# A change to a kernel

A Trainium2 kernel in raw Bass. Each change is traced through the code before it is run; then its result is given, and at the end why.

## The inputs

From the reference program:

~~~python
D_MODEL = 1024
BATCH = 1
SEQ = 1024
DEPTH = 1
CHUNK = 64
HEAD_DIM = 64
ATT_HEADS = (D_MODEL // 2) // HEAD_DIM
ATT_KV_HEADS = ATT_HEADS // 4
ATT_GROUP = ATT_HEADS // ATT_KV_HEADS
WINDOW = 128
WINDOW_CHUNKS = WINDOW // CHUNK
RWKV_HEADS = (D_MODEL // 2) // HEAD_DIM
ATT_WIDTH = ATT_HEADS * HEAD_DIM
KV_WIDTH = ATT_KV_HEADS * HEAD_DIM
RWKV_WIDTH = RWKV_HEADS * HEAD_DIM
MIX_WIDTH = ATT_WIDTH + RWKV_WIDTH
DECAY_LORA = 64
AAA_LORA = 64
GATE_LORA = 128
ATT_PROJ = ATT_WIDTH + 2 * KV_WIDTH
RWKV_PROJ = 3 * RWKV_WIDTH + DECAY_LORA + AAA_LORA + GATE_LORA
IN_PROJ = ATT_PROJ + RWKV_PROJ
ATT_SPLITS = [ATT_WIDTH, ATT_WIDTH + KV_WIDTH]
RWKV_SPLITS = [RWKV_WIDTH, 2 * RWKV_WIDTH, 3 * RWKV_WIDTH,
               3 * RWKV_WIDTH + DECAY_LORA, 3 * RWKV_WIDTH + DECAY_LORA + AAA_LORA]
D_FF = 2816
CONV_WIDTH = 3
NORM_EPS = 1e-6
GN_EPS = HEAD_DIM * 1e-5
kernel_name = "hymba_swa_sink_rwkv7_convglu_sandwich"
_drawn_inputs = setup_inputs
def setup_inputs(seed: int = 0) -> dict:
    key = jax.random.key(seed)
    ks = jax.random.split(key, 24)
    L = DEPTH
    nrm = lambda k, shape, scale: jax.random.normal(k, shape, jnp.float32) * scale
    gain = lambda k, n: 1.0 + nrm(k, (L, n), 0.02)
    return {
        "x": nrm(ks[0], (BATCH, SEQ, D_MODEL), 1.0),
        "norm_mix_pre": gain(ks[1], D_MODEL),
        "w_in": nrm(ks[2], (L, D_MODEL, IN_PROJ), D_MODEL ** -0.5),
        "attn_sinks": nrm(ks[3], (L, ATT_HEADS), 0.5),
        "rwkv_mu": jax.random.uniform(ks[4], (L, RWKV_PROJ), jnp.float32, 0.0, 1.0),
        "rwkv_w0": jax.random.uniform(ks[5], (L, RWKV_WIDTH), jnp.float32, -5.0, 1.0),
        "rwkv_w_w2": nrm(ks[6], (L, DECAY_LORA, RWKV_WIDTH), DECAY_LORA ** -0.5),
        "rwkv_a0": nrm(ks[7], (L, RWKV_WIDTH), 0.1),
        "rwkv_w_a2": nrm(ks[8], (L, AAA_LORA, RWKV_WIDTH), AAA_LORA ** -0.5),
        "rwkv_w_g2": nrm(ks[9], (L, GATE_LORA, RWKV_WIDTH), GATE_LORA ** -0.5),
        "rwkv_k_k": 0.85 + nrm(ks[10], (L, RWKV_WIDTH), 0.05),
        "rwkv_k_a": 1.0 + nrm(ks[11], (L, RWKV_WIDTH), 0.05),
        "rwkv_r_k": nrm(ks[12], (L, RWKV_HEADS, HEAD_DIM), 0.1),
        "rwkv_ln_w": gain(ks[13], RWKV_WIDTH),
        "rwkv_ln_b": nrm(ks[14], (L, RWKV_WIDTH), 0.01),
        "w_out": nrm(ks[15], (L, MIX_WIDTH, D_MODEL), MIX_WIDTH ** -0.5),
        "norm_mix_post": gain(ks[16], D_MODEL),
        "norm_ffn_pre": gain(ks[17], D_MODEL),
        "ffn_w_up": nrm(ks[18], (L, D_MODEL, 2 * D_FF), D_MODEL ** -0.5),
        "ffn_conv_w": nrm(ks[19], (L, CONV_WIDTH, 2 * D_FF), CONV_WIDTH ** -0.5),
        "ffn_conv_b": nrm(ks[20], (L, 2 * D_FF), 0.01),
        "ffn_w_down": nrm(ks[21], (L, D_FF, D_MODEL), D_FF ** -0.5),
        "norm_ffn_post": gain(ks[22], D_MODEL),
    }
def setup_inputs(seed=0):
    import zlib
    import numpy as np
    out = dict(_drawn_inputs(seed))
    spreads = {}
    factors = {'attn_sinks': 3.284,
     'rwkv_ln_w': 3.805,
     'rwkv_ln_b': 7.996,
     'norm_mix_post': 3.477,
     'norm_ffn_pre': 3.439,
     'ffn_conv_b': 6.858,
     'norm_ffn_post': 4.904}
    for name, (base, spread) in spreads.items():
        noise = np.random.default_rng([zlib.crc32(name.encode()), seed]).standard_normal(out[name].shape)
        drawn = base * np.exp(spread * noise) if base else spread * noise
        out[name] = __import__('jax').numpy.asarray(drawn.astype(out[name].dtype))
    for name, factor in factors.items():
        out[name] = (out[name] * factor).astype(out[name].dtype)
    return out
~~~

## The kernel

This version passes the check below. Parts that the changes do not touch are left out, as marked.

~~~python
from contextlib import ExitStack
import numpy as np
import concourse.bass as bass
from concourse import mybir
P = 128
D, SEQ, HALF, FF = 1024, 1024, 512, 2816
HALVES, NT = SEQ // HALF, HALF // P
KT = D // P
CH, HD, HEADS, NP = 64, 64, 8, 4
PJ = FF // P
WIN = 3 * CH
LEVELS = (1, 2, 4, 8, 16, 32)
RAWS, SPLITS = 4, 2
DECAY = float(np.exp(-0.5))
EPS, GN_EPS = 1e-6, HD * 1e-5
ATT = 768
HID = 1e30
F32, F32R = mybir.dt.float32, mybir.dt.float32r
# ... lines 19 to 24 stand in the diff
        self.sem, self.names, self.base, self.times, self.at = sem, names, base, times, 0
    def after(self, name, it=0):
        return self.base + self.names.index(name) + 1 + it * len(self.names)
    def end(self):
        return self.base + len(self.names) * self.times
    def step(self, name):
        assert self.names[self.at % len(self.names)] == name, (self.names[self.at % len(self.names)], name)
        self.at += 1
        return 1
def norm_steps():
    pe = [f"tr{i}_{b}" for i in range(NT) for b in range(2)]
# ... lines 36 to 62 stand in the diff
    units = [f"u{u}" for u in range(20)]
    shift = [f"{k}{n}" for n in range(4) for k in "bdsc"]
    both = [f"{k}{n}" for n in range(4) for k in "se"]
    first = ["s0", "s1"]
    phases = {
# ... lines 68 to 70 left out
        "q": (units[:4] + ["ss", "vt"] + [f"{k}{p}" for p in range(NP) for k in "wa"] + [f"bc{p}" for p in range(NP)],
# ... lines 72 to 74 left out
              + [f"{k}{p}" for p in range(NP) for k in ("kn", "b")],
# ... lines 76 to 89 stand in the diff
        "fnorm": (npe, nact, nvec, [], 1),
# ... lines 91 to 99 left out
    base = dict(pe=0, act=0, vec=4, pool=3)
# ... lines 101 to 107 left out
    halves = []
    for hf in range(HALVES):
        half = {}
        for name, row in phases.items():
            if name == "norm" and hf:
                row = early["norm"]
# ... lines 114 to 122 left out
def build(nc, a, out):
    with ExitStack() as ctx:
        def sem(name):
            return ctx.enter_context(nc.semaphore(name))
        lo_end = (nc.sbuf_base + 31) // 32 * 32
        cursor = [lo_end]
        def sb(name, shape, dt=F32, at=None):
            size = int(np.prod(shape[1:])) * 4
            where = cursor[0] if at is None else at
            t = nc.alloc_sbuf_tensor_at("s_" + name, list(shape), dt, offset=where)
            if at is None:
                cursor[0] = where + (size + 31) // 32 * 32
            return t
        bank = [ctx.enter_context(nc.psum_tensor(f"bank{b}", [P, 512], F32)) for b in range(8)]
# ... lines 137 to 146 left out
        kT = sb("kT", [P, P + HALF])
        vA = sb("vA", [P, NT + 1, P])
# ... lines 149 to 155 stand in the diff
        wlo = [sb(f"wlo{n}", [P, D], F32R) for n in range(SPLITS)]
        xhi_at = cursor[0]
        xhi = sb("xhi", [P, KT, HALF], F32R)
        xlo = sb("xlo", [P, KT, HALF], F32R)
# ... lines 160 to 166 left out
        rows_y, rows_a, bv = rkv[:, 0], rkv[:, 2], qT
        sg = sb("sg", [P, HALF])
# ... lines 169 to 171 left out
        chunks = sb("chunks", [P, 512])
        lora = sb("lora", [P, 512])
        wg2 = sb("wg2", [P, 512])
        mid = cursor[0]
# ... lines 176 to 182 left out
        sq = [sb(f"sq{p}", [P, HALF]) for p in range(NP)]
        endB = cursor[0]
        cursor[0] = xhi_at
# ... lines 186 to 191 left out
        cursor[0] = ring_at
        AN, BT, KTl, RT, Vst, KP, BP, RKp = (sb(n, [P, 512]) for n in ("AN", "BT", "KTl", "RT", "Vst", "KP", "BP", "RKp"))
        G, MKA, MRB, MRK = (sb(n, [P, 2, NP, P]) for n in ("G", "MKA", "MRB", "MRK"))
        assert cursor[0] <= xhi_at
        cursor[0] = mid
        At, Kt, Bt, Vt = (sb(n, [P, 512]) for n in ("At", "Kt", "Bt", "Vt"))
# ... lines 198 to 203 stand in the diff
        glo = sb("glo", [P, PJ, HALF], F32R)
# ... lines 205 to 207 left out
        cc = [[sb(f"cc{n}{m}", [P, HALF]) for m in range(2)] for n in range(2)]
# ... lines 209 to 218 stand in the diff
        xr, fo = (nc.alloc_sbuf_tensor_at(f"s_{n}", [P, NT, D], F32, offset=fo_at) for n in ("xr", "fo"))
        assert max(endB, endD, endF, cursor[0]) <= nc.sbuf_usable_end
# ... lines 221 to 236 stand in the diff
                self.steps, self.it = halves[hf][ph]["vec"], it
                self.step = self.steps.step
            def after(self, name):
                return self.steps.after(name, self.it)
        def begin(e, hf, phase, me):
            steps = halves[hf][phase]
            if hf or phase != "norm":
                e.wait_ge(pe_steps, steps["pe"].base)
                e.wait_ge(act_steps, steps["act"].base)
            e.wait_ge(vec_steps, steps["vec"].base)
            e.wait_ge(pool_steps, steps["pool"].base)
# ... lines 248 to 256 left out
        first = {}
        for hf in range(HALVES):
# ... lines 259 to 262 left out
        def landed(hf, ph, u, it=0):
# ... lines 264 to 288 left out
        def split_hi(e, hf, ph, u, it, st, name):
            e.wait_ge(w_in_[u % RAWS], landed(hf, ph, u, it))
            used = slot_before(hf, ph, u, it, SPLITS)
            if used:
                e.wait_ge(pe_steps, after(used[0], used[1], "pe", f"u{used[2]}", used[3]))
            e.activation(whi[u % SPLITS][:], raw[u % RAWS][:], ACT.Copy).then_inc(act_steps, st.step(name))
# ... lines 295 to 300 left out
        def _(e):
# ... lines 302 to 320 left out
            x_tiles(0)
            first_units(0)
            for hf in range(HALVES):
                for dst, src in ((spread, "spread"), (edge, "edge"), (table, "alibi" if hf else "first"),
                                 (chunks, "chunks"), (lora, "lora"), (wg2, "wg2")):
                    e.dma_start(dst[:], a[src]).then_inc(mix_in, 16)
# ... lines 327 to 332 stand in the diff
                    load(hf, "q", u, 0, w1[:, :, HD * u:HD * u + HD], r3[u][:, :, 0:HD])
                    e.dma_start(r3[u][:, :, HD:P], w1[:, :, 256 + HD * u:320 + HD * u]).then_inc(w_in_[u], 16)
# ... lines 335 to 342 stand in the diff
                        e.wait_ge(pe_steps, halves[hf]["gate"]["pe"].end())
                        e.wait_ge(act_steps, halves[hf]["gate"]["act"].end())
# ... lines 345 to 376 left out
        def _(e):
            e.wait_ge(const_in, 32)
            def turn(hf, ph, name, dst, pieces):
                for n, src in enumerate(pieces):
                    m = e.transpose(dst[:, P * n:P * n + P], src, ident)
                m.then_inc(pe_steps, halves[hf][ph]["pe"].step(name))
# ... lines 383 to 429 left out
            def mix_tile(hf, ph, t):
# ... lines 431 to 460 left out
                def Y(lv):
# ... lines 462 to 469 left out
                def T(lv):
                    for odd in range(2):
                        e.wait_ge(vec_steps, done("vec", f"TT{lv}_{odd}"))
# ... lines 473 to 478 stand in the diff
                        e.wait_ge(act_steps, done("act", f"PT{n - 2}"))
                    turn(hf, ph, f"PT{n}", bank[6 + n % 2],
# ... lines 481 to 507 left out
                e.wait_ge(vec_steps, done("vec", "MKA0"))
                products("MRB0", 0, bank[1], BT, RT)
# ... lines 510 to 515 stand in the diff
                products("MRB1", 1, bank[0], BT, RT)
# ... lines 517 to 605 left out
            for hf in range(HALVES):
# ... lines 607 to 609 left out
                        norm_tile(hf, "norm", i, xr)
# ... lines 611 to 613 left out
                with e.Fori(0, 3) as g:
                    for u in range(4):
# ... lines 616 to 622 stand in the diff
                for u in range(4):
# ... lines 624 to 644 stand in the diff
                    rows(hf, "out", u, 0, xhi, xlo, 2 * (u % 4), bank[4 * n:4 * n + 4], 0, KT - 1)
                begin(e, hf, "fnorm", "pe")
# ... lines 647 to 665 left out
        def _(e):
# ... lines 667 to 671 left out
            def root(hf, ph):
                e.wait_ge(vec_steps, after(hf, ph, "vec", "ms"))
                e.activation(small[:, 8:12], small[:, 4:8], ACT.Sqrt).then_inc(act_steps, halves[hf][ph]["act"].step("root"))
            def columns_hi(hf, ph, i):
                for b in range(2):
                    e.wait_ge(pe_steps, after(hf, ph, "pe", f"tr{i}_{b}"))
                    e.activation(xhi[:, 4 * b:4 * b + 4, P * i:P * i + P],
                                 bank[2 * (i % 2) + b][:].rearrange("p (k n) -> p k n", k=4), ACT.Copy).then_inc(act_steps, halves[hf][ph]["act"].step(f"hi{i}_{b}"))
            def ready(hf, ph, t):
# ... lines 681 to 690 stand in the diff
                e.activation(Ep[:], Lp[:], ACT.Exp, scale=-DECAY).then_inc(act_steps, st.step("Ep"))
                e.activation(qs[:], tile(qT).rearrange("p (j n) -> p j n", j=NP), ACT.Copy, scale=HD ** -0.5).then_inc(act_steps, st.step("qs"))
                e.activation(kw[:], kT[:, bass.ds(t * P + CH, WIN)], ACT.Copy).then_inc(act_steps, st.step("kw"))
            def mix_tile(hf, ph, t):
                st = halves[hf][ph]["act"]
                done, last = tile_counts(hf, ph, t)
                def act(name, dst, src, fn=ACT.Copy, **kw):
                    e.activation(dst, src, fn, **kw).then_inc(act_steps, st.step(name))
# ... lines 699 to 704 left out
                def out_of(name, dst, b, pe_name):
                    e.wait_ge(pe_steps, done("pe", pe_name))
                    act(name, dst, b)
# ... lines 708 to 716 left out
                e.wait_ge(pool_steps, last("pool", "BV"))
# ... lines 718 to 736 stand in the diff
                pt(2)
                pt(3)
                out_of("TAT", TAT[:], bank[5][:], "TAT")
                for c in range(2):
# ... lines 741 to 747 stand in the diff
                    act(nm, parity(tile(rows_y), odd), parity_bank(yb[odd]))
            for hf in range(HALVES):
# ... lines 750 to 789 left out
                def squares(p):
                    k_p = rkv[:, 1, :, P * p:P * p + P]
                    e.activation(sq[p][:].rearrange("p (t n) -> p t n", t=NT), k_p, ACT.Square,
                                 scale=par[:, KK_ + p:KK_ + p + 1]).then_inc(act_steps, st.step(f"sq{p}"))
# ... lines 794 to 808 left out
                for p in range(NP):
                    for nm, dst_, off, b in (("w", sig, W0, 4), ("a", av, A0, 5)):
                        e.wait_ge(pe_steps, after(hf, "q", "pe", f"{nm}{p}"))
                        e.activation(dst_[:, :, P * p:P * p + P],
                                     bank[b][:].rearrange("p (t n) -> p t n", t=NT), ACT.Sigmoid,
                                     bias=par[:, off + p:off + p + 1]).then_inc(act_steps, st.step(f"{nm}_{p}"))
                e.wait_ge(pe_steps, after(hf, "q", "pe", "vt"))
# ... lines 816 to 839 stand in the diff
                        split_hi(e, hf, "out", u + 2, 0, st, f"s{u}")
# ... lines 841 to 904 left out
        def _(e):
            for n, cell in enumerate((shcar[:], cvcar[:], vA[:, 0, :], H[0][:])):
                e.memset(cell, 0.0).then_inc(sems["vec"], 1)
# ... lines 908 to 914 left out
            def norm(v, hf, ph, src, dst, gains):
                rstd(v, hf, ph)
                e.wait_ge(gain_in, 16 * gains)
                def scaled(i):
                    e.scalar_tensor_tensor(dst[:, i, :], src[:, i, :], small[:, 12 + i:13 + i], gain[:], ALU.mult, ALU.mult).then_inc(vec_steps, v.step(f"xs{i}"))
                scaled(0)
                for i in range(NT):
                    if i + 1 < NT:
                        scaled(i + 1)
                    for b in range(2):
                        e.wait_ge(act_steps, after(hf, ph, "act", f"hi{i}_{b}"))
                        cols = (slice(None), slice(4 * b, 4 * b + 4), slice(P * i, P * i + P))
                        e.tensor_tensor(xlo[cols], bank[2 * (i % 2) + b][:].rearrange("p (k n) -> p k n", k=4), xhi[cols].bitcast(F32), ALU.subtract).then_inc(vec_steps, v.step(f"lo{i}_{b}"))
            def shift_tile(v, n, copied, mu, car, dst, four=True):
# ... lines 929 to 937 left out
# ... lines 938 to 944 stand in the diff
                    e.tensor_tensor(Lp[:], tile(L), tile(sig), ALU.subtract).then_inc(vec_steps, v.step("Lp"))
                if part != 0:
                    e.wait_ge(act_steps, after(hf, ph, "act", "Ep", v.it))
                    e.scalar_tensor_tensor(AN[:], tile(kk), -1.0, Ep[:], ALU.mult, ALU.mult).then_inc(vec_steps, v.step("AN"))
# ... lines 949 to 956 stand in the diff
# ... lines 957 to 971 left out
                def Y(lv):
# ... lines 973 to 979 left out
                e.tensor_tensor(RT[:], tile(rkv[:, 0]), E[:], ALU.mult).then_inc(vec_steps, v.step("RT"))
                e.wait_ge(pool_steps, last("pool", "Wb"))
# ... lines 982 to 988 stand in the diff
# ... lines 989 to 1000 left out
                e.tensor_tensor(den8[:, 5, :], den8[:, 0, :], sink, ALU.max).then_inc(vec_steps, v.step("m"))
                e.wait_ge(vec_steps, v.after("m"))
# ... lines 1003 to 1017 stand in the diff
                e.wait_ge(vec_steps, v.after("den"))
# ... lines 1019 to 1025 stand in the diff
                e.tensor_tensor(rows_a[:, bass.ds(t, 1), :].rearrange("p a (h n) -> p (a h) n", h=HEADS), bank[6][:].rearrange("p (h n) -> p h n", h=HEADS),
                                den8[:, 0, :].unsqueeze(2).to_broadcast([P, HEADS, CH]), ALU.mult).then_inc(vec_steps, v.step("PV"))
                e.wait_ge(pe_steps, done("pe", "bonus"))
                e.tensor_copy(small[:, 32:40], bank[7][:, 0:8]).then_inc(vec_steps, v.step("bon"))
                for c in range(2):
                    nm = "ab"[c]
                    e.wait_ge(pe_steps, done("pe", "HB" + nm))
# ... lines 1033 to 1039 stand in the diff
                if hf == 0:
                    begin(e, hf, "norm", "vec")
# ... lines 1042 to 1045 left out
                with e.Fori(0, 3) as g:
                    v = Pass(hf, "rkv", g)
                    for n in range(4):
                        shift_tile(v, n, after(hf, "rkv", "act", f"e{n}", g),
# ... lines 1050 to 1056 stand in the diff
                for p in range(NP):
                    e.tensor_scalar(kk[:, :, P * p:P * p + P], rkv[:, 1, :, P * p:P * p + P], par[:, KK_ + p:KK_ + p + 1], None, ALU.mult).then_inc(vec_steps, v.step(f"kr{p}"))
# ... lines 1059 to 1077 left out
                for p in range(NP):
# ... lines 1079 to 1082 left out
                    e.tensor_tensor(av[part], av[part], kk[part], ALU.mult).then_inc(vec_steps, v.step(f"b{p}"))
                begin(e, hf, "prep", "vec")
# ... lines 1085 to 1127 stand in the diff
                v = Pass(hf, "post")
# ... lines 1129 to 1183 left out
        def _(e):
            for cell in (kT[:, 0:P], HW[:], rn[:, 0, :]):
                e.memset(cell, 0.0).then_inc(sems["pool"], 1)
            e.wait_ge(const_in, 32)
# ... lines 1188 to 1199 stand in the diff
                tile = lambda x, n: x[:, n, bass.ds(t, 1), :].rearrange("p a d -> p (a d)")
                e.wait_ge(pe_steps, last("pe", "bonus"))
                tt(hf, ph, "RK", RKp[:], tile(rkv, 0), tile(rkv, 1), ALU.mult)
                e.wait_ge(vec_steps, done("vec", "sb3"))
                e.nop(nofuse=True)
                e.tensor_copy(table[:, :, 0:CH], edge[:]).then_inc(pool_steps, halves[hf][ph]["pool"].step("tab"))
                def decayed(c):
# ... lines 1207 to 1219 stand in the diff
                    split_lo(e, hf, "rkv", u, 0)
# ... lines 1221 to 1228 left out
                st = halves[hf]["q"]["pool"]
# ... lines 1230 to 1244 stand in the diff
                    split_lo(e, hf, "up", u, 0)
# ... lines 1246 to 1254 left out
    same = (i[:, None] // CH) == (i[None, :] // CH)
# ... lines 1256 to 1273 left out
    first = alibi.copy()
    first[:, :, 0:CH] = -HID
    chunks = np.ones((P, 512), f)
# ... lines 1277 to 1283 left out
    eye, lower, upper, uppeq, levels, ones8, spread, alibi, first, chunks = constants()
# ... lines 1285 to 1316 left out
~~~

## The check

Each version is built for the chip and then run in the instruction-level simulator with its race detector on. The run must end, and the outputs must be finite and agree with the reference within bounds. A version can fail by a data race, a semaphore race, a deadlock, NaN or inf, wrong values, a read of memory that it has not written, or a refusal by the build. The simulator fills memory that was never written with NaN and refuses most reads of bytes that still belong to an earlier tile.

## Change 1, to the kernel above

~~~diff
--- before.py
+++ after.py
@@ -19,6 +19,7 @@
 ALU, ACT, AX = mybir.AluOpType, mybir.ActivationFunctionType, mybir.AxisListType.X
 MU, W0, A0, KK_, KA, CW, CB, RK = 0, 14, 18, 22, 26, 30, 30 + 6 * PJ, 30 + 8 * PJ
 NPAR = RK + 8
+TURNS = [f"a{i}" for i in range(NT)] + [f"y{i}" for i in range(NT)]
 class Steps:
     def __init__(self, sem, names, base, times):
         assert len(set(names)) == len(names)
@@ -36,27 +37,31 @@
     act = [f"sq{i}" for i in range(NT)] + ["root"] + [f"hi{i}_{b}" for i in range(NT) for b in range(2)]
     vec = ["ms", "rstd", "xs0"] + [n for i in range(NT) for n in ([f"xs{i + 1}"] if i < 3 else []) + [f"lo{i}_0", f"lo{i}_1"]]
     return pe, act, vec
-def loop_steps(more):
+def gate_steps(on):
+    return (["gsum", "gmean", "gyc"], ["gssq", "gvar"], ["grstd", "gyn"]) if on else ([], [], [])
+def loop_steps(more, gated):
+    g0, g1, g2 = gate_steps(gated)
     lv = [[f"Y{v}_0", f"Y{v}_1"] for v in range(7)]
     tt = [[f"TT{v}_0", f"TT{v}_1"] for v in range(7)]
     tr = [[f"T{v}_0", f"T{v}_1"] for v in range(7)]
     pe = (["G0", "G1", "trA", "trV", "sc0", "sc1"] + lv[1] + ["sc2", "trK"] + tr[1] + ["MKA0"]
           + lv[2] + ["sc3"] + tt[2] + ["MKA1"] + tr[2]
-          + lv[3] + ["MRB0"] + tt[3] + ["trB"] + tr[3]
+          + lv[3] + ["MRB0"] + tt[3] + ["trB"] + (["gp"] if gated else []) + tr[3]
           + lv[4] + ["MRB1"] + tt[4] + ["PT0"] + tr[4]
           + lv[5] + ["MRK0"] + tt[5] + ["PT1", "MRK1"] + tr[5]
           + lv[6] + ["X1"] + tt[6] + ["PT2", "PT3", "Z", "TAT", "PV", "bonus",
           "UAa", "HVa", "RHa", "HBa", "UAb", "HVb", "RHb", "HBb", "YU"])
     ready = ["E", "Ei", "Ep", "qs", "kw"]
-    act = (["trA", "trV", "trK"] + tr[1] + tr[2] + ["ex0", "ex1", "ex2", "ex3", "trB"] + tr[3]
-           + ["ex4", "ex5", "ex6", "ex7", "esink", "PT0"] + tr[4] + ["PT1"] + tr[5]
+    act = (["trA", "trV", "trK"] + (["gt"] if gated else []) + tr[1] + tr[2] + ["ex0", "ex1", "ex2", "ex3", "trB"] + (["gsq"] if gated else []) + tr[3]
+           + (["gb"] if gated else [])
+           + ["ex4", "ex5", "ex6", "ex7", "esink", "PT0"] + tr[4] + (["groot"] if gated else []) + ["PT1"] + tr[5]
            + ["X1", "PT2", "PT3", "TAT", "Ua0", "Ua1"] + (ready if more else []) + ["Ub0", "Ub1", "Y0", "Y"])
     vec = (["RT", "wend", "G0", "G1", "sb0", "mx0", "sb1", "mx1", "Y1_0", "TT1_0", "Y1_1", "TT1_1",
-            "sb2", "mx2", "MKA0"] + lv[2] + ["sb3"] + tt[2] + ["mx3", "m", "nm", "sd", "MKA1"]
-           + lv[3] + ["MRB0"] + tt[3] + lv[4] + ["MRB1"] + tt[4] + lv[5] + ["MRK0"] + tt[5] + ["MRK1", "den", "rden"]
+            "sb2", "mx2", "MKA0"] + lv[2] + ["sb3"] + tt[2] + ["mx3", "m", "nm", "sd", "MKA1"] + g0
+           + lv[3] + ["MRB0"] + tt[3] + g1 + lv[4] + ["MRB1"] + tt[4] + lv[5] + ["MRK0"] + tt[5] + g2 + ["MRK1", "den", "rden"]
            + lv[6] + tt[6] + (["Lp"] if more else []) + ["PV", "bon", "Ha"]
            + (["AN", "BT", "KT", "Vst"] if more else []) + ["Hb"])
-    pool = ["RK", "tab", "Wa", "BV", "Wb"] + (["KP", "BP"] if more else [])
+    pool = ["RK", "tab", "Wa"] + (["glw", "glb", "gbv", "gg"] if gated else []) + ["BV", "Wb"] + (["KP", "BP"] if more else [])
     return pe, act, vec, pool
 def plan(sems):
     npe, nact, nvec = norm_steps()
@@ -76,14 +81,14 @@
               units[:4] + ["zp"], 1),
         "prep": ([], ["E", "Ei", "Ep", "qs", "kw"], ["Lp", "AN", "BT", "KT", "Vst", "scan1", "scan2", "scan3"],
                  ["KP", "BP"], 1),
-        "mix": (*loop_steps(True), NT - 1),
-        "mix_end": (*loop_steps(False), 1),
-        "gate": ([f"g{i}" for i in range(NT)] + [f"tr{b}_{i}" for i in range(NT) for b in range(2)],
-                 [f"{k}{i}" for i in range(2) for k in ("sq", "root", "h0_", "h1_")] + first
-                 + [f"{k}{i}" for i in range(2, NT) for k in ("sq", "root", "h0_", "h1_")],
-                 [f"{k}{i}" for i in range(NT) for k in
-                  ("sum", "mean", "yc", "ssq", "var", "rstd", "yn", "lw", "lb", "bv", "g", "l0_", "l1_")],
-                 ["kT", "vA"], 1),
+        "mix_first": (*loop_steps(True, False), 1),
+        "mix": (*loop_steps(True, True), NT - 2),
+        "mix_end": (*loop_steps(False, True), 1),
+        "gate": (["gp"] + [f"tr_{n}" for n in TURNS],
+                 ["gb", "hi_a0", "gsq", "hi_a1"] + first + ["groot"] + [f"hi_{n}" for n in TURNS[2:]],
+                 gate_steps(True)[0] + ["lo_a0"] + gate_steps(True)[1] + ["lo_a1"] + gate_steps(True)[2]
+                 + [f"lo_{n}" for n in TURNS[2:]],
+                 ["kT", "vA", "glw", "glb", "gbv", "gg"], 1),
         "out": (units[:8], [f"s{u}" for u in range(8)], [], units[:8], 1),
         "post": ([], [f"{k}{i}" for i in range(NT) for k in ("sqa", "sqb", "root")],
                  [f"{k}{i}" for i in range(NT) for k in ("ss", "ms", "rstd", "ma", "mb", "h")], [], 1),
@@ -149,7 +154,7 @@
         gain = sb("gain", [P, D])
         small = sb("small", [P, 64])
         wend = sb("wend", [P, HEADS])
-        den8 = sb("den8", [P, 6, HEADS])
+        den8 = sb("den8", [P, 9, HEADS])
         ring_at = cursor[0]
         raw = [sb(f"raw{n}", [P, D]) for n in range(RAWS)]
         whi = [sb(f"whi{n}", [P, D], F32R) for n in range(SPLITS)]
@@ -198,6 +203,10 @@
         Yb, Tb, Tt = (sb(n, [P, 2, NP, P]) for n in ("Yb", "Tb", "Tt"))
         X1, U, TAT = (sb(n, [P, 512]) for n in ("X1", "U", "TAT"))
         kw = sb("kw", [P, WIN])
+        cursor[0] = max(cursor[0], endB)
+        gyn, gsq, gb, lnw, lnb = (sb(n, [P, 512]) for n in ("gyn", "gsq", "gb", "lnw", "lnb"))
+        gt = sb("gt", [P, P])
+        endD = cursor[0]
         endD = cursor[0]
         cursor[0] = free
         ghi = sb("ghi", [P, PJ, HALF], F32R)
@@ -209,10 +218,6 @@
         gl = sb("gl", [P, HALF])
         endF = cursor[0]
         xt_at = free
-        cursor[0] = mid
-        gyn = sb("gyn", [P, 512])
-        gsq = sb("gsq", [P, 512])
-        lnw, lnb = sb("lnw", [P, 512]), sb("lnb", [P, 512])
         xn = nc.alloc_sbuf_tensor_at("s_xn", [P, NT, D], F32, offset=xt_at)
         jk = nc.alloc_sbuf_tensor_at("s_jk", [P, D], F32, offset=xhi_at + KT * HALF * 4)
         fj = nc.alloc_sbuf_tensor_at("s_fj", [P, D], F32, offset=xt_at)
@@ -221,16 +226,20 @@
         sems = {e: sem(f"{e}_steps") for e in ("pe", "act", "vec", "pool")}
         const_in, mix_in = sem("const_in"), sem("mix_in")
         w_in_ = [sem(f"w_raw{n}") for n in range(RAWS)]
-        x_in, gain_in, ln_in, h_in, y_out = sem("x_in"), sem("gain_in"), sem("ln_in"), sem("h_in"), sem("y_out")
+        x_in, gain_in, h_in, y_out = sem("x_in"), sem("gain_in"), sem("h_in"), sem("y_out")
         halves, order = plan(sems)
         pe_steps, act_steps, vec_steps, pool_steps = (sems[n] for n in ("pe", "act", "vec", "pool"))
         def after(hf, phase, eng, name, it=0):
             return halves[hf][phase][eng].after(name, it)
+        def tile_pass(ph, t):
+            return t - 1 if ph == "mix" else 0
         def tile_counts(hf, ph, t):
             def done(eng, name):
-                return after(hf, ph, eng, name, t if ph == "mix" else 0)
+                return after(hf, ph, eng, name, tile_pass(ph, t))
             def last(eng, name):
-                return after(hf, "mix", eng, name, t - 1)
+                if ph == "mix_first":
+                    return halves[hf][ph][eng].base
+                return after(hf, "mix", eng, name, tile_pass("mix", t - 1))
             return done, last
         class Pass:
             def __init__(self, hf, ph, it=0):
@@ -327,6 +336,12 @@
                 with e.Fori(1, 3) as g:
                     for u in range(4):
                         load(hf, "rkv", u, g, w1[:, :, bass.ds(g * 512 + (ATT + P * u), P)], r3[u])
+                before = halves[hf - 1]["last"] if hf else halves[hf]["norm"]
+                e.wait_ge(pe_steps, before["pe"].end())
+                e.wait_ge(act_steps, before["act"].end())
+                e.wait_ge(vec_steps, before["vec"].end())
+                for dst, src in ((lnw, "ln_w"), (lnb, "ln_b")):
+                    e.dma_start(dst[:], a[src]).then_inc(mix_in, 16)
                 for u, c in enumerate((2304, 2432, 512, 640)):
                     load(hf, "lora", u, 0, w1[:, :, c:c + P], r3[u])
                 for u in range(4):
@@ -335,8 +350,6 @@
                 e.wait_ge(act_steps, after(hf, "mix_end", "act", "Y"))
                 e.wait_ge(vec_steps, after(hf, "mix_end", "vec", "Hb"))
                 e.wait_ge(sems["pe"], halves[hf]["mix_end"]["pe"].end())
-                e.dma_start(lnw[:], a["ln_w"]).then_inc(ln_in, 16)
-                e.dma_start(lnb[:], a["ln_b"]).then_inc(ln_in, 16)
                 e.dma_start(gain[:], a["g_mix_post"]).then_inc(gain_in, 16)
                 for u in range(8):
                     if u == 6:
@@ -473,6 +486,8 @@
                         turn(hf, ph, f"T{lv}_{odd}", bank[4 + odd], [Tt[:, odd, n, :] for n in range(NP)])
                 def probs(n):
                     e.wait_ge(act_steps, done("act", f"ex{2 * n + 1}"))
+                    if n == 0 and ph != "mix_first":
+                        e.wait_ge(act_steps, done("act", "gb"))
                     if n < 2:
                         e.wait_ge(vec_steps, done("vec", f"sb{n + 2}"))
                     else:
@@ -510,6 +525,10 @@
                 TT(3)
                 e.wait_ge(vec_steps, done("vec", "MKA1"))
                 turn(hf, ph, "trB", bank[0], [BP[:, P * p:P * p + P] for p in range(NP)])
+                if ph != "mix_first":
+                    e.wait_ge(vec_steps, done("vec", "sb2"))
+                    e.wait_ge(act_steps, done("act", "gt"))
+                    e.matmul(bank[6][:], gt[:], wg2[:], start=True, stop=True).then_inc(pe_steps, st.step("gp"))
                 T(3)
                 Y(4)
                 e.wait_ge(act_steps, done("act", "trB"))
@@ -616,7 +635,7 @@
                         if u < 4:
                             e.wait_ge(act_steps, after(hf, "rkv", "act", f"e{u}", g - 1))
                         columns(hf, "rkv", u, g, bank[u])
-                e.wait_ge(mix_in, 96 * (hf + 1))
+                e.wait_ge(mix_in, 128 * (hf + 1))
                 for u in range(4):
                     e.wait_ge(act_steps, after(hf, "rkv", "act", f"e{u}", 2))
                     columns(hf, "lora", u, 0, bank[u])
@@ -624,21 +643,21 @@
                     e.wait_ge(act_steps, after(hf, "lora", "act", f"e{u}"))
                     columns(hf, "q", u, 0, bank[u])
                 lora_tiles(hf)
-                begin(e, hf, "mix", "pe")
-                with e.Fori(0, NT - 1) as t:
+                begin(e, hf, "mix_first", "pe")
+                mix_tile(hf, "mix_first", 0)
+                with e.Fori(1, NT - 1) as t:
                     mix_tile(hf, "mix", t)
                 mix_tile(hf, "mix_end", NT - 1)
                 begin(e, hf, "gate", "pe")
-                def g_tile(i):
-                    e.matmul(bank[4 + i][:], sg[:, P * i:P * i + P], wg2[:], start=True, stop=True).then_inc(pe_steps, halves[hf]["gate"]["pe"].step(f"g{i}"))
-                for i in range(NT):
-                    g_tile(i)
-                for i in range(NT):
-                    for b in range(2):
-                        e.wait_ge(vec_steps, after(hf, "gate", "vec", f"g{i}"))
-                        if i:
-                            e.wait_ge(vec_steps, after(hf, "gate", "vec", f"l{b}_{i - 1}"))
-                        turn(hf, "gate", f"tr{b}_{i}", bank[b], [(rows_y if b else rows_a)[:, i, P * k:P * k + P] for k in range(4)])
+                st = halves[hf]["gate"]["pe"]
+                e.matmul(bank[7][:], sg[:, P * (NT - 1):P * NT], wg2[:], start=True, stop=True).then_inc(pe_steps, st.step("gp"))
+                for n, name in enumerate(TURNS):
+                    i = n % NT
+                    if n >= NT:
+                        e.wait_ge(vec_steps, after(hf, "gate", "vec", f"lo_a{i}"))
+                    if name == "y3":
+                        e.wait_ge(pool_steps, after(hf, "gate", "pool", "gg"))
+                    turn(hf, "gate", f"tr_{name}", bank[i], [(rows_y if n >= NT else rows_a)[:, i, P * k:P * k + P] for k in range(4)])
                 begin(e, hf, "out", "pe")
                 for u in range(8):
                     n = u // 4
@@ -681,10 +700,10 @@
                 st = halves[hf][ph]["act"]
                 def tile(x):
                     return x[:, bass.ds(t, 1), :].rearrange("p a d -> p (a d)")
-                it = t - 1 if ph == "mix" else 0
-                if ph == "mix":
+                it = tile_pass(ph, t - 1)
+                if ph != "prep":
                     e.wait_ge(vec_steps, after(hf, ph, "vec", "wend", it))
-                    e.wait_ge(pool_steps, after(hf, ph, "pool", "BP", it - 1))
+                    e.wait_ge(pool_steps, tile_counts(hf, ph, t - 1)[1]("pool", "BP"))
                 e.activation(E[:], tile(L), ACT.Exp, scale=-DECAY).then_inc(act_steps, st.step("E"))
                 e.activation(Ei[:], tile(L), ACT.Exp, scale=DECAY).then_inc(act_steps, st.step("Ei"))
                 e.wait_ge(vec_steps, after(hf, ph, "vec", "Lp", it))
@@ -718,19 +737,29 @@
                 out_of("trA", At[:], bank[0][:], "trA")
                 out_of("trV", Vt[:], bank[1][:], "trV")
                 out_of("trK", Kt[:], bank[0][:], "trK")
+                if ph != "mix_first":
+                    act("gt", gt[:], sg[:, bass.ds((t - 1) * P, P)])
                 T(1)
                 T(2)
                 e.wait_ge(vec_steps, done("vec", "nm"))
                 for h in range(4):
                     ex(h)
                 out_of("trB", Bt[:], bank[0][:], "trB")
+                if ph != "mix_first":
+                    e.wait_ge(vec_steps, done("vec", "gyc"))
+                    act("gsq", gsq[:], gyn[:], ACT.Square)
                 T(3)
+                if ph != "mix_first":
+                    out_of("gb", gb[:], bank[6][:], "gp")
                 for h in range(4, 8):
                     ex(h)
                 e.wait_ge(vec_steps, done("vec", "sd"))
                 act("esink", den8[:, 4, :], den8[:, 2, :], ACT.Exp)
                 pt(0)
                 T(4)
+                if ph != "mix_first":
+                    e.wait_ge(vec_steps, done("vec", "gvar"))
+                    act("groot", den8[:, 7, :], den8[:, 6, :], ACT.Sqrt)
                 pt(1)
                 T(5)
                 out_of("X1", X1[:], bank[1][:], "X1")
@@ -741,7 +770,7 @@
                     cs, nm = slice(CH * c, CH * c + CH), "ab"[c]
                     for odd in range(2):
                         out_of(f"U{nm}{odd}", parity(U[cs, :], odd), parity_bank(ub[odd][cs, :]), "UA" + nm)
-                    if c == 0 and ph == "mix":
+                    if c == 0 and ph != "mix_end":
                         ready(hf, ph, t + 1)
                 e.wait_ge(pe_steps, done("pe", "YU"))
                 for odd, nm in enumerate(("Y0", "Y")):
@@ -816,24 +845,31 @@
                 e.activation(vA[:, 1:1 + NT, :], bank[7][:].rearrange("p (t n) -> p t n", t=NT), ACT.Copy).then_inc(act_steps, st.step("vt"))
                 e.wait_ge(vec_steps, after(hf, "q", "vec", "scan0"))
                 ready(hf, "prep", 0)
-                begin(e, hf, "mix", "act")
-                with e.Fori(0, NT - 1) as t:
+                begin(e, hf, "mix_first", "act")
+                mix_tile(hf, "mix_first", 0)
+                with e.Fori(1, NT - 1) as t:
                     mix_tile(hf, "mix", t)
                 mix_tile(hf, "mix_end", NT - 1)
                 begin(e, hf, "gate", "act")
                 st = halves[hf]["gate"]["act"]
-                for i in range(NT):
-                    if i == 2:
-                        for u in range(2):
-                            split_hi(e, hf, "out", u, 0, st, f"s{u}")
-                    e.wait_ge(vec_steps, after(hf, "gate", "vec", f"yc{i}"))
-                    e.activation(gsq[:], gyn[:], ACT.Square).then_inc(act_steps, st.step(f"sq{i}"))
-                    e.wait_ge(vec_steps, after(hf, "gate", "vec", f"var{i}"))
-                    e.activation(den8[:, 2, :], den8[:, 1, :], ACT.Sqrt).then_inc(act_steps, st.step(f"root{i}"))
-                    for b in range(2):
-                        e.wait_ge(pe_steps, after(hf, "gate", "pe", f"tr{b}_{i}"))
-                        e.activation(xhi[:, 4 * b:4 * b + 4, P * i:P * i + P],
-                                             bank[b][:].rearrange("p (k n) -> p k n", k=4), ACT.Copy).then_inc(act_steps, st.step(f"h{b}_{i}"))
+                def hi(name):
+                    n = TURNS.index(name)
+                    b, i = n // NT, n % NT
+                    e.wait_ge(pe_steps, after(hf, "gate", "pe", f"tr_{name}"))
+                    e.activation(xhi[:, 4 * b:4 * b + 4, P * i:P * i + P],
+                                 bank[i][:].rearrange("p (k n) -> p k n", k=4), ACT.Copy).then_inc(act_steps, st.step(f"hi_{name}"))
+                e.wait_ge(pe_steps, after(hf, "gate", "pe", "gp"))
+                e.activation(gb[:], bank[7][:], ACT.Copy).then_inc(act_steps, st.step("gb"))
+                hi("a0")
+                e.wait_ge(vec_steps, after(hf, "gate", "vec", "gyc"))
+                e.activation(gsq[:], gyn[:], ACT.Square).then_inc(act_steps, st.step("gsq"))
+                hi("a1")
+                for u in range(2):
+                    split_hi(e, hf, "out", u, 0, st, f"s{u}")
+                e.wait_ge(vec_steps, after(hf, "gate", "vec", "gvar"))
+                e.activation(den8[:, 7, :], den8[:, 6, :], ACT.Sqrt).then_inc(act_steps, st.step("groot"))
+                for name in TURNS[2:]:
+                    hi(name)
                 st = halves[hf]["out"]["act"]
                 for u in range(8):
                     if u < 6:
@@ -938,7 +974,7 @@
                 e.scalar_tensor_tensor(dst, x, mu, y, ALU.mult, ALU.add).then_inc(vec_steps, v.step(f"s{n}"))
                 e.tensor_copy(car, s[:, HALF:HALF + 1]).then_inc(vec_steps, v.step(f"c{n}"))
             def ready(hf, ph, t, part=2):
-                v = Pass(hf, ph, t - 1 if ph == "mix" else 0)
+                v = Pass(hf, ph, tile_pass(ph, t - 1))
                 def tile(x):
                     return x[:, bass.ds(t, 1), :].rearrange("p a d -> p (a d)")
                 if part != 1:
@@ -949,8 +985,27 @@
                     e.tensor_tensor(BT[:], tile(av), Ei[:], ALU.mult).then_inc(vec_steps, v.step("BT"))
                     e.tensor_tensor(KTl[:], tile(rkv[:, 1]), Ei[:], ALU.mult).then_inc(vec_steps, v.step("KT"))
                     e.tensor_copy(Vst[:], tile(rkv[:, 2])).then_inc(vec_steps, v.step("Vst"))
+            def centre(v, t):
+                rows = rows_y[:, bass.ds(t, 1), :].rearrange("p a (h n) -> p (a h) n", h=HEADS)
+                e.tensor_reduce(den8[:, 8, :], rows, AX, ALU.add).then_inc(vec_steps, v.step("gsum"))
+                e.wait_ge(vec_steps, v.after("gsum"))
+                e.tensor_scalar(den8[:, 8, :], den8[:, 8, :], 1.0 / HD, None, ALU.mult).then_inc(vec_steps, v.step("gmean"))
+                e.wait_ge(vec_steps, v.after("gmean"))
+                e.tensor_tensor(gyn[:].rearrange("p (h n) -> p h n", h=HEADS), rows,
+                                den8[:, 8, :].unsqueeze(2).to_broadcast([P, HEADS, HD]), ALU.subtract).then_inc(vec_steps, v.step("gyc"))
+            def variance(v, squared):
+                e.wait_ge(act_steps, squared)
+                e.tensor_reduce(den8[:, 6, :], gsq[:].rearrange("p (h n) -> p h n", h=HEADS), AX, ALU.add).then_inc(vec_steps, v.step("gssq"))
+                e.wait_ge(vec_steps, v.after("gssq"))
+                e.tensor_scalar(den8[:, 6, :], den8[:, 6, :], 1.0 / HD, GN_EPS, ALU.mult, ALU.add).then_inc(vec_steps, v.step("gvar"))
+            def scale(v, root):
+                e.wait_ge(act_steps, root)
+                e.reciprocal(den8[:, 8, :], den8[:, 7, :]).then_inc(vec_steps, v.step("grstd"))
+                e.wait_ge(vec_steps, v.after("grstd"))
+                g8 = gyn[:].rearrange("p (h n) -> p h n", h=HEADS)
+                e.tensor_tensor(g8, g8, den8[:, 8, :].unsqueeze(2).to_broadcast([P, HEADS, HD]), ALU.mult).then_inc(vec_steps, v.step("gyn"))
             def mix_tile(hf, ph, t):
-                v = Pass(hf, ph, t if ph == "mix" else 0)
+                v = Pass(hf, ph, tile_pass(ph, t))
                 done, last = tile_counts(hf, ph, t)
                 def tile(x):
                     return x[:, bass.ds(t, 1), :].rearrange("p a d -> p (a d)")
@@ -982,7 +1037,7 @@
                 e.tensor_copy(wend[:].unsqueeze(2), E[:].rearrange("p (c n) -> p c n", c=8)[:, :, CH - 1:CH]).then_inc(vec_steps, v.step("wend"))
                 masked("G0", G, 0, bank[2], lower)
                 masked("G1", G, 1, bank[3], lower)
-                e.wait_ge(pool_steps, last("pool", "tab"))
+                e.wait_ge(pool_steps, last("pool", "BV"))
                 for j in range(2):
                     scores(j)
                     highest(j)
@@ -1003,15 +1058,23 @@
                 e.tensor_scalar(den8[:, 1, :], den8[:, 5, :], -1.0, None, ALU.mult).then_inc(vec_steps, v.step("nm"))
                 e.tensor_tensor(den8[:, 2, :], sink, den8[:, 5, :], ALU.subtract).then_inc(vec_steps, v.step("sd"))
                 masked("MKA1", MKA, 1, bank[0], upper)
+                if ph != "mix_first":
+                    e.wait_ge(act_steps, last("act", "Y"))
+                    e.wait_ge(pool_steps, last("pool", "BV"))
+                    centre(v, t - 1)
                 Y(3)
                 masked("MRB0", MRB, 0, bank[1], uppeq)
                 TT(3)
+                if ph != "mix_first":
+                    variance(v, done("act", "gsq"))
                 Y(4)
                 masked("MRB1", MRB, 1, bank[0], uppeq)
                 TT(4)
                 Y(5)
                 masked("MRK0", MRK, 0, bank[1], uppeq)
                 TT(5)
+                if ph != "mix_first":
+                    scale(v, done("act", "groot"))
                 masked("MRK1", MRK, 1, bank[0], uppeq)
                 e.wait_ge(act_steps, done("act", "esink"))
                 e.tensor_tensor(den8[:, 4, :], den8[:, 3, :], den8[:, 4, :], ALU.add).then_inc(vec_steps, v.step("den"))
@@ -1019,7 +1082,7 @@
                 e.reciprocal(den8[:, 0, :], den8[:, 4, :]).then_inc(vec_steps, v.step("rden"))
                 Y(6)
                 TT(6)
-                if ph == "mix":
+                if ph != "mix_end":
                     ready(hf, ph, t + 1, 0)
                 e.wait_ge(pe_steps, done("pe", "PV"))
                 e.wait_ge(vec_steps, v.after("rden"))
@@ -1033,7 +1096,7 @@
                     e.wait_ge(pool_steps, done("pool", "W" + nm))
                     b = bank[5] if c == 0 else bank[2]
                     e.tensor_tensor(H[1 - c][:], HW[:], b[:, 0:NP * HD].rearrange("p (a n) -> p a n", a=NP), ALU.add).then_inc(vec_steps, v.step("H" + nm))
-                    if c == 0 and ph == "mix":
+                    if c == 0 and ph != "mix_end":
                         e.wait_ge(pool_steps, last("pool", "BP"))
                         ready(hf, ph, t + 1, 1)
             for hf in range(HALVES):
@@ -1050,7 +1113,7 @@
                                    par[:, bass.ds(g * 4 + n, 1)], shcar[:, bass.ds(g * 4 + n, 1)],
                                    rkv[:, bass.ds(g, 1), :, P * n:P * n + P].rearrange("p a t n -> p (a t) n"))
                 v = Pass(hf, "lora")
-                e.wait_ge(mix_in, 96 * (hf + 1))
+                e.wait_ge(mix_in, 128 * (hf + 1))
                 for n, dst in enumerate((wa, gd)):
                     shift_tile(v, n, after(hf, "lora", "act", f"e{n}"), par[:, 12 + n:13 + n],
                                shcar[:, 12 + n:13 + n], dst[:], four=False)
@@ -1085,43 +1148,26 @@
                 ready(hf, "prep", 0)
                 for t in range(1, NT):
                     scan(Pass(hf, "prep"), t)
-                begin(e, hf, "mix", "vec")
-                with e.Fori(0, NT - 1) as t:
+                begin(e, hf, "mix_first", "vec")
+                mix_tile(hf, "mix_first", 0)
+                with e.Fori(1, NT - 1) as t:
                     mix_tile(hf, "mix", t)
                 mix_tile(hf, "mix_end", NT - 1)
                 begin(e, hf, "gate", "vec")
-                e.wait_ge(ln_in, 32 * (hf + 1))
                 v = Pass(hf, "gate")
-                g8 = gyn[:].rearrange("p (h n) -> p h n", h=HEADS)
-                each = lambda x: x.unsqueeze(2).to_broadcast([P, HEADS, HD])
-                for i in range(NT):
-                    y8 = rows_y[:, i, :].rearrange("p (h n) -> p h n", h=HEADS)
-                    e.tensor_reduce(den8[:, 0, :], y8, AX, ALU.add).then_inc(vec_steps, v.step(f"sum{i}"))
-                    e.wait_ge(vec_steps, v.after(f"sum{i}"))
-                    e.tensor_scalar(den8[:, 0, :], den8[:, 0, :], 1.0 / HD, None, ALU.mult).then_inc(vec_steps, v.step(f"mean{i}"))
-                    e.wait_ge(vec_steps, v.after(f"mean{i}"))
-                    e.tensor_tensor(g8, y8, each(den8[:, 0, :]), ALU.subtract).then_inc(vec_steps, v.step(f"yc{i}"))
-                    e.wait_ge(act_steps, after(hf, "gate", "act", f"sq{i}"))
-                    e.tensor_reduce(den8[:, 1, :], gsq[:].rearrange("p (h n) -> p h n", h=HEADS), AX, ALU.add).then_inc(vec_steps, v.step(f"ssq{i}"))
-                    e.wait_ge(vec_steps, v.after(f"ssq{i}"))
-                    e.tensor_scalar(den8[:, 1, :], den8[:, 1, :], 1.0 / HD, GN_EPS, ALU.mult, ALU.add).then_inc(vec_steps, v.step(f"var{i}"))
-                    e.wait_ge(act_steps, after(hf, "gate", "act", f"root{i}"))
-                    e.reciprocal(den8[:, 3, :], den8[:, 2, :]).then_inc(vec_steps, v.step(f"rstd{i}"))
-                    e.wait_ge(vec_steps, v.after(f"rstd{i}"))
-                    e.tensor_tensor(g8, g8, each(den8[:, 3, :]), ALU.mult).then_inc(vec_steps, v.step(f"yn{i}"))
-                    e.wait_ge(vec_steps, v.after(f"yn{i}"))
-                    e.tensor_tensor(gyn[:], gyn[:], lnw[:], ALU.mult).then_inc(vec_steps, v.step(f"lw{i}"))
-                    e.wait_ge(vec_steps, v.after(f"lw{i}"))
-                    e.tensor_tensor(gyn[:], gyn[:], lnb[:], ALU.add).then_inc(vec_steps, v.step(f"lb{i}"))
-                    e.wait_ge(vec_steps, v.after(f"lb{i}"))
-                    e.tensor_tensor(gyn[:], gyn[:], bv[:, i, :], ALU.add).then_inc(vec_steps, v.step(f"bv{i}"))
-                    e.wait_ge(vec_steps, v.after(f"bv{i}"))
-                    e.wait_ge(pe_steps, after(hf, "gate", "pe", f"g{i}"))
-                    e.tensor_tensor(rows_y[:, i, :], gyn[:], bank[4 + i][:], ALU.mult).then_inc(vec_steps, v.step(f"g{i}"))
-                    for b in range(2):
-                        e.wait_ge(act_steps, after(hf, "gate", "act", f"h{b}_{i}"))
-                        cols = (slice(None), slice(4 * b, 4 * b + 4), slice(P * i, P * i + P))
-                        e.tensor_tensor(xlo[cols], bank[b][:].rearrange("p (k n) -> p k n", k=4), xhi[cols].bitcast(F32), ALU.subtract).then_inc(vec_steps, v.step(f"l{b}_{i}"))
+                def lo(name):
+                    n = TURNS.index(name)
+                    b, i = n // NT, n % NT
+                    e.wait_ge(act_steps, after(hf, "gate", "act", f"hi_{name}"))
+                    cols = (slice(None), slice(4 * b, 4 * b + 4), slice(P * i, P * i + P))
+                    e.tensor_tensor(xlo[cols], bank[i][:].rearrange("p (k n) -> p k n", k=4), xhi[cols].bitcast(F32), ALU.subtract).then_inc(vec_steps, v.step(f"lo_{name}"))
+                centre(v, NT - 1)
+                lo("a0")
+                variance(v, after(hf, "gate", "act", "gsq"))
+                lo("a1")
+                scale(v, after(hf, "gate", "act", "groot"))
+                for name in TURNS[2:]:
+                    lo(name)
                 begin(e, hf, "post", "vec")
                 e.wait_ge(gain_in, 16 * (4 * hf + 2))
                 e.wait_ge(h_in, 16 * NT * (hf + 1))
@@ -1188,12 +1234,25 @@
             def tt(hf, ph, name, dst, x, y, op):
                 e.tensor_tensor(dst, x, y, op).then_inc(pool_steps, halves[hf][ph]["pool"].step(name))
             def ready(hf, ph, t):
-                it = t - 1 if ph == "mix" else 0
+                it = tile_pass(ph, t - 1)
                 c8 = lambda x: x[:].rearrange("p (c n) -> p c n", c=8)
                 wc = c8(E)[:, :, CH - 1:CH].to_broadcast([P, 8, CH])
                 e.wait_ge(vec_steps, after(hf, ph, "vec", "KT", it))
                 tt(hf, ph, "KP", c8(KP), c8(KTl), wc, ALU.mult)
                 tt(hf, ph, "BP", c8(BP), c8(BT), wc, ALU.mult)
+            def gate(hf, ph, t, scaled, gated):
+                steps = halves[hf][ph]["pool"]
+                it = tile_pass(ph, t + 1)
+                row = lambda x: x[:, bass.ds(t, 1), :].rearrange("p a d -> p (a d)")
+                e.wait_ge(vec_steps, scaled)
+                tt(hf, ph, "glw", gyn[:], gyn[:], lnw[:], ALU.mult)
+                e.wait_ge(pool_steps, steps.after("glw", it))
+                tt(hf, ph, "glb", gyn[:], gyn[:], lnb[:], ALU.add)
+                e.wait_ge(pool_steps, steps.after("glb", it))
+                tt(hf, ph, "gbv", gyn[:], gyn[:], row(bv), ALU.add)
+                e.wait_ge(pool_steps, steps.after("gbv", it))
+                e.wait_ge(act_steps, gated)
+                tt(hf, ph, "gg", row(rows_y), gyn[:], gb[:], ALU.mult)
             def mix_tile(hf, ph, t):
                 done, last = tile_counts(hf, ph, t)
                 c8 = lambda x: x[:].rearrange("p (c n) -> p c n", c=8)
@@ -1207,13 +1266,15 @@
                     w = wend[:].rearrange("p (a c) -> p a c", a=NP)[:, :, c:c + 1].to_broadcast([P, NP, HD])
                     tt(hf, ph, "W" + "ab"[c], HW[:], H[c][:], w, ALU.mult)
                 decayed(0)
+                if ph != "mix_first":
+                    gate(hf, ph, t - 1, done("vec", "gyn"), done("act", "gb"))
                 e.wait_ge(act_steps, done("act", "trV"))
                 e.wait_ge(vec_steps, done("vec", "bon"))
                 tt(hf, ph, "BV", bv[:, bass.ds(t, 1), :].rearrange("p a (h n) -> p (a h) n", h=HEADS), c8(Vt),
                    small[:, 32:40].unsqueeze(2).to_broadcast([P, HEADS, HD]), ALU.mult)
                 e.wait_ge(vec_steps, done("vec", "Ha"))
                 decayed(1)
-                if ph == "mix":
+                if ph != "mix_end":
                     ready(hf, ph, t + 1)
             for hf in range(HALVES):
                 for u in range(4):
@@ -1230,15 +1291,17 @@
                 e.memset(pr[:, :, 0:CH], 0.0).then_inc(pool_steps, st.step("zp"))
                 begin(e, hf, "prep", "pool")
                 ready(hf, "prep", 0)
-                begin(e, hf, "mix", "pool")
-                e.wait_ge(mix_in, 96 * (hf + 1))
-                with e.Fori(0, NT - 1) as t:
+                begin(e, hf, "mix_first", "pool")
+                e.wait_ge(mix_in, 128 * (hf + 1))
+                mix_tile(hf, "mix_first", 0)
+                with e.Fori(1, NT - 1) as t:
                     mix_tile(hf, "mix", t)
                 mix_tile(hf, "mix_end", NT - 1)
                 begin(e, hf, "gate", "pool")
                 st = halves[hf]["gate"]["pool"]
                 e.tensor_copy(kT[:, 0:P], kT[:, HALF:HALF + P]).then_inc(pool_steps, st.step("kT"))
                 e.tensor_copy(vA[:, 0, :], vA[:, NT, :]).then_inc(pool_steps, st.step("vA"))
+                gate(hf, "gate", NT - 1, after(hf, "gate", "vec", "gyn"), after(hf, "gate", "act", "gb"))
                 for u in range(8):
                     split_lo(e, hf, "out", u, 0)
                 for u in range(4):
~~~

### Trace

1. Hunks in order.
 - `TURNS` names eight transposes, a0..a3 and y0..y3.
 - `gate_steps` and `loop_steps(more, gated)` put the gate of tile t-1 inside mix tile t, with gp, gt, gsq, gb, groot, the vector groups and glw..gg.
 - The plan has `mix_first` (1 pass), `mix` (2 passes), `mix_end` (1), and a shorter `gate`.
 - `den8` grows to 9 rows. gyn, gsq, lnw and lnb move to `max(cursor[0], endB)`, and gb and gt are new there.
 - `ln_in` is removed. lnw and lnb load early on `mix_in`, and 96 becomes 128.
 - `tile_pass`, `tile_counts` and `ready` are re-indexed.
 - PE: gp goes into bank 6 in the loop and bank 7 in the gate. Gate turns use banks 0-3.
 - ACT, vector and pool get their gate pieces. The vector wait on `tab` becomes a wait on `BV`.

2. Emission order against the lists, since `step` asserts it.
 - PE emits trB, gp, T(3), and the list has trB, gp, tr[3].
 - ACT emits trK, gt, T1, T2, ex0-3, trB, gsq, T3, gb, ex4-7, esink, PT0, T4, groot, PT1. The list agrees.
 - Vector emits MKA1, gsum/gmean/gyc, Y3, MRB0, TT3, gssq/gvar, ..., TT5, grstd/gyn, MRK1. It agrees.
 - Pool emits RK, tab, Wa, glw, glb, gbv, gg, BV, Wb, KP, BP. It agrees.
 - The gate phase: ACT gb, hi_a0, gsq, hi_a1, s0, s1, groot, then `TURNS[2:]`; vector centre, lo_a0, variance, lo_a1, scale, rest. Both match.

3. Pass numbers. Tile 1 has pass 0, tile 2 pass 1. Does `last` at t=1 name the right count? `tile_pass("mix", 0)` is -1, so the value is the mix base minus the number of names after this one in the gated list. `mix_first` lacks the gated names, so the value is right only if no gated name follows.
 - Pool BV: Wb, KP, BP follow in both lists, so it is exact. Wb and BP are exact also.
 - PE bonus: gp precedes it, exact. ACT Y is the last name, exact.
 - Pool tab: four gated names follow, so the old wait would have been too small. The diff replaces it by `last("pool", "BV")`, and BV follows tab in pool order.
 At t=3, `last` gives pass 1, the final mix pass. In `mix_first` it is the phase base, which `begin` waits for anyway. Any `last` in left-out lines cannot be checked.

4. `ready`. Called from mix tile t with t+1, it uses pass t-1, this tile's own. From `mix_first` it uses pass 0. The BP wait goes through `tile_counts(hf, ph, t - 1)`, which for tile 1 gives the -1 pass of BP: the mix base, the end of `mix_first`, whose last name is BP. Closed.

5. Bank 6. gp waits `sb2` and writes bank 6. The existing PT0 wait on sb2 shows that the scores in bank 6 are free then. ACT copies bank 6 to gb, and `probs(0)` waits for `gb` before PT0 rewrites it. PT2 and PV follow on the same queue. No other engine reads bank 6 in that interval in the printed lines. In the gate, gp uses bank 7 and turns use banks 0..3; y_i waits `lo_a{i}`, and lo_a{i} itself waited hi_a{i}, so both readers are finished.

6. Is there a cycle in the loop?
 - ACT gsq needs gyc, which follows MKA1 on vector and needs only earlier-tile Y and BV.
 - Vector gssq needs gsq, behind ACT trB, behind PE trB. PE trB needs TT3 on PE, which needs vector Y3, all before gssq.
 - PE T3 needs vector TT3, also before gssq.
 - ACT groot needs gvar, before vector Y4. Vector grstd needs groot, which precedes pt(1) and follows T4, whose input is vector TT4, earlier.
 - PE PT0 needs gb; gb needs gp, earlier on PE.
 - Pool glw needs gyn and precedes BV. Vector Ha needs Wa, which pool issued before the gate.
 No cycle. In the gate phase y3 needs gg, which needs gyn; gyn comes before lo_a2, and hi_a2 is not required for it. Also open.

7. gyn across engines. Writers in one tile: vector gyc, vector gyn, pool glw/glb/gbv. ACT reads it for gsq. Vector's rewrite waits groot, later on ACT than gsq. Pool waits gyn, then its own step between each op. The next tile's gyc waits `last("pool", "BV")`, after gg on pool.
 Does completion of BV show completion of gg? The Trainium skill's GPSIMD page says pool cores are not held together between instructions, each core working its own partitions in order; gg and BV are both elementwise on the same partitions, and each instruction completes only when all cores have drained. BV's completion therefore covers every core's share of gg.

8. gb, gsq, den8.
 - ACT rewrites gb after waiting the previous BV (before trA), so gg has read it.
 - gsq is rewritten after the previous gvar was awaited for groot.
 - den8 row 6 is read by groot, which vector awaited in `scale`; row 7 is rewritten after this tile's gvar, behind the previous grstd on vector; row 8 has waits after gsum, gmean and grstd. The skill's vector page warns that the same-engine read needs such a wait, and it is there.
 - Rows 0-5 remain the softmax's.

9. gt and sg. ACT copies `sg[:, (t-1)*P]`; PE waits gt. Its rewrite follows the previous tile's gb, which waited gp. wg2 is already covered by the PE wait on mix_in. The operands are fp32 in SBUF with 512 output columns, one bank. Pool's four operations touch SBUF only, as required since it has no PSUM port.

10. rows_y and bv. Tile t-1 of rows_y was written by ACT Y0/Y; vector waits `last("act","Y")` before gsum. Pool gg waits gyn, which follows gyc's read. bv tile t-1 was written by pool BV in the previous tile: pool reads it after waiting gyn, and vector had waited that BV in front of gsum, so the read is ordered. In the gate phase `begin` supplies the same. PE y0..y2 read gated rows after `begin`; y3 waits gg.

11. lnw and lnb. mix_in gets 8 x 16 = 128 per half, and PE, vector and pool all wait 128*(hf+1). Pool waits before `mix_first`, its first gate read being in tile 1. The sync queue waits the ends of norm (half 0) or last (half 1) on PE, ACT and vector before writing, and these phases do not need the lora loads behind it. Could another tenant still use those bytes? xn belongs to norm work in post and fnorm, and the F buffers to FFN work of the previous half. The position of `fo_at` and the y_out waits are left out, so an overlap of lnw with an output DMA in flight cannot be settled.

12. Out phase. The loads at u == 6 wait the gate ends of PE and ACT. PE's end includes tr_y3, which waited gg, so pool is finished with gyn, gb, lnw, lnb. The out weights' earlier loads overwrite the ring after mix_end; the gate operands are outside it.

13. Space. The move uses 5 x 2048 + 512 = 10752 bytes above the larger of D's end and endB. The bases are left out, so no total can be formed. D was reused from `mid`, while F carries ghi and glo at 45056 bytes each, so endF may well be the larger bound.

14. Weighing. No fault follows from the printed lines. The riskiest new access is the vector rewrite of gyn after MKA1 against pool's gg of the tile before; `e.wait_ge(pool_steps, last("pool", "BV"))` in front of `centre` closes it, exact even at t=1. What remains is the unseen address of fo against the early lnw/lnb DMA, unseen `last` names at t=1, and the space bound. The forecast is a pass.

Verdict before the run: it passes the check (chance of passing: 79 in 100).

### Result

The version passed the check.

## Why change 1 passed

A near version failed with a data race:

~~~text
RaceCondition: Single-core race (core 0)
WRITE(s_lnw_131) without proper synchronization with prior op WRITE(s_xr_149) that updates x_in to 64, but this WRITE only waited on x_in >= 0. Both are SDMA packets (numbered per (queue, engine) ring, over the whole run, in the order their producers registered them): prior is packets on HWDGE queue of SP (qSPDynamicHW) engines 0,1,2,3,4,5,6,7,8,9,10,11,12,13,14,15 (#5 on engine 0); current is packets on HWDGE queue of SP (qSPDynamicHW) engines 0,1,2,3,4,5,6,7,8,9,10,11,12,13,14,15 (#17 on engine 0): same ring (engine 0), but no packet from #5 up to (not including) #17 carries DMB or WB, and a [cut]
[cut]
~~~

From that version to this one:

~~~diff
--- before.py
+++ after.py
@@ -332,10 +332,15 @@
             for hf in range(HALVES):
                 for dst, src in ((spread, "spread"), (edge, "edge"), (table, "alibi" if hf else "first"),
-                                 (chunks, "chunks"), (lora, "lora"), (wg2, "wg2"),
-                                 (lnw, "ln_w"), (lnb, "ln_b")):
+                                 (chunks, "chunks"), (lora, "lora"), (wg2, "wg2")):
                     e.dma_start(dst[:], a[src]).then_inc(mix_in, 16)
                 with e.Fori(1, 3) as g:
                     for u in range(4):
                         load(hf, "rkv", u, g, w1[:, :, bass.ds(g * 512 + (ATT + P * u), P)], r3[u])
+                before = halves[hf - 1]["last"] if hf else halves[hf]["norm"]
+                e.wait_ge(pe_steps, before["pe"].end())
+                e.wait_ge(act_steps, before["act"].end())
+                e.wait_ge(vec_steps, before["vec"].end())
+                for dst, src in ((lnw, "ln_w"), (lnb, "ln_b")):
+                    e.dma_start(dst[:], a[src]).then_inc(mix_in, 16)
                 for u, c in enumerate((2304, 2432, 512, 640)):
                     load(hf, "lora", u, 0, w1[:, :, c:c + P], r3[u])
~~~

The weak place is the early load of `lnw` and `lnb`. The change moves them from `mid` to the space above `max(cursor[0], endB)` and loads them on SP before the mix phases instead of after `mix_end`. The near version issued them with the constants at the top of each half. The message shows the result: WRITE(s_lnw_131) against the earlier WRITE(s_xr_149), with `x_in` to reach 64 and only `x_in >= 0` waited on. So the new home of `lnw` shares bytes with `xr`, whose loads could still be in flight, since SP had not waited for them. Both writes sit in one ring, and the Trainium skill says that two DMAs on one engine and queue are not ordered; a completion semaphore is needed.

This version puts three waits in front, among them `e.wait_ge(vec_steps, before["vec"].end())` with `before = halves[hf]["norm"]` in half 0. Norm consumes `xr`, so its end comes after the tiles landed and were read. The `x_in` waits inside norm are left out, so that link is likely. In half 1 `before` is `halves[hf - 1]["last"]`, for the previous half's tenants of the region. Consumers are held by `e.wait_ge(mix_in, 128 * (hf + 1))`: eight loads of 16 per half.

On a chip. No chip run of this version is shown, and a pass in the simulator leaves that open.

The trace in hindsight. The forecast was right. Step 11 decided it: it found the PE, ACT and vector waits before the `lnw` and `lnb` loads. It asked about "xn belongs to norm" and the F buffers but never named `xr`, although `xr` and `fo` are both allocated at `offset=fo_at`; the near message names `xr`. Step 14 took the `gyn` rewrite as riskiest; its wait on `BV` is exact, but the near fault lay elsewhere. Recounted: 10752 and 45056 bytes, 128 per half, and `tab` with four gated names behind it all hold. Steps 3, 11 and 13 left parts open on left-out lines; the pass settles the overlap of `lnw` with `fo` and the space bound for the simulator and build.

To carry over. When a buffer moves to a new offset and its DMA load moves earlier, list every tenant of the new bytes, input loads in flight included, and find the semaphore wait that ends each one before the load, since a shared queue does not order two DMA writes of the same bytes.
